# A change to a kernel

A Trainium2 kernel in raw Bass. Each change is traced through the code before it is run; then its result is given, and at the end why.

## The inputs

From the reference program:

~~~python
D_MODEL = 1024
BATCH = 1
SEQ = 1024
DEPTH = 2
CTX_LEN = 256
GRID_W = 64
MIX_W = D_MODEL
FOURIER_W = MIX_W // 4
FOURIER_GROUPS = 4
FOURIER_GD = FOURIER_W // FOURIER_GROUPS
POOL_W = MIX_W // 4
POOL_WINDOWS = (2, 4, 8, 16)
POOL_GD = POOL_W // len(POOL_WINDOWS)
ATTN_W = MIX_W - FOURIER_W - POOL_W
QK_DIM = 64
V_DIM = 2 * QK_DIM
N_HEADS = ATTN_W // V_DIM
QK_W = N_HEADS * 2 * QK_DIM
Q_BLOCK = 128
ROPE_THETA = 10000.0
EPS = 1e-6
A_OFF = 0
B_OFF = A_OFF + FOURIER_W
Q_OFF = B_OFF + POOL_W
K_OFF = Q_OFF + QK_W
V_OFF = K_OFF + QK_W
G_OFF = V_OFF + ATTN_W
IN_W = G_OFF + MIX_W
DEPTH_2 = 1
CHUNK = 64
SUB = 16
N_SUB = CHUNK // SUB
A_HEADS = 8
A_DK = 128
A_KEY = A_HEADS * A_DK
A_DV = D_MODEL // A_HEADS
B_HEADS = 4
B_KEY = D_MODEL // 2
B_DK = B_KEY // B_HEADS
B_DV = D_MODEL // B_HEADS
B_RANK = 16
B_GATE_NORM = 16.0
C_HEADS = 8
C_DK = 128
C_KEY = C_HEADS * C_DK
C_DV = D_MODEL // C_HEADS
C_CONV = 4
C_QKV = 2 * C_KEY + D_MODEL
D_FF = 4 * D_MODEL
def setup_inputs(seed=0):
    out = dict(first_inputs(seed))
    for name, value in second_inputs(seed + 1).items():
        if name != "x":
            out[name + "_2"] = value
    return out
def setup_inputs(seed=0):
    import zlib
    import numpy as np
    out = dict(_drawn_inputs(seed))
    spreads = {}
    factors = {'qk_norm_g': 8.0, 'lam_vecs': 2.81, 'subln_g': 3.789}
    for name, (base, spread) in spreads.items():
        noise = np.random.default_rng([zlib.crc32(name.encode()), seed]).standard_normal(out[name].shape)
        drawn = base * np.exp(spread * noise) if base else spread * noise
        out[name] = jnp.asarray(drawn.astype(out[name].dtype))
    for name, factor in factors.items():
        out[name] = (out[name] * factor).astype(out[name].dtype)
    return out
~~~

## The kernel

This version passes the check below. Parts that the changes do not touch are left out, as marked.

~~~python
from contextlib import ExitStack, contextmanager
import math
import concourse.bass as bass
import concourse.mybir as mybir
F32 = mybir.dt.float32
F32R = mybir.dt.float32r
ALU = mybir.AluOpType
ACT = mybir.ActivationFunctionType
AX = mybir.AxisListType
P = 128
D = 1024
KD = D // P
SEQ, CTX = 1024, 256
NT, NTC = SEQ // P, CTX // P
NTA = NT + NTC
DEPTH = 2
EPS = 1e-6
CH = 512
FW = 256
HEADS, QK, DV = 4, 64, 128
# ... lines 21 to 24 left out
FF = 4096
CK = 128
NCK = SEQ // CK
LEVELS = 7
# ... lines 29 to 41 left out
    before = nc.snapshot_sems()
# ... lines 43 to 45 left out
def modulations(C):
    nc, ins = C.nc, C.ins
# ... lines 48 to 50 left out
    with ExitStack() as st:
        sb = lambda n, s: st.enter_context(nc.sbuf_tensor(f"m_{n}", s, F32))
        sem = lambda n: nc.alloc_semaphore(f"m_{n}")
# ... lines 54 to 63 left out
        ps = st.enter_context(nc.psum_tensor("m_ps", [P, NB, CH], F32))
# ... lines 65 to 133 left out
        def _(act):
# ... lines 135 to 139 left out
            act.copy(C.narrow_hi[:], narrow[:]).then_inc(s_hi, 1)
        @block.tensor
        def _(pe):
            def turn(l):
                pe.wait_ge(s_ev, NCH * l + 4)
                if l == 0:
                    pe.wait_ge(s_id, 16)
                for j in range(16):
                    mm = pe.transpose(psT[:, l, j, :], mrow[:, l, j * P:(j + 1) * P], C.ident[0:2, 0:2])
                mm.then_inc(s_T, 1)
# ... lines 150 to 198 left out
def norm_transpose(C, tag, segs, first_loads):
    nc = C.nc
    with ExitStack() as st:
        sb = lambda n, s: st.enter_context(nc.sbuf_tensor(f"{tag}_{n}", s, F32))
        sem = lambda n: nc.alloc_semaphore(f"{tag}_{n}")
# ... lines 204 to 208 left out
        pt = st.enter_context(nc.psum_tensor(f"{tag}_pt", [P, 2, KD, P], F32))
# ... lines 210 to 227 left out
        def _(act):
            act.sem_inc(s_eA, 2)
            for (t0, m, r), n0 in zip(segs, bases):
                with act.Fori(0, m // 2) as i:
# ... lines 232 to 236 left out
                    for b in range(2):
# ... lines 238 to 243 left out
                        act.copy(part(C.hi, 0, t0 + 2 * i + b), full[:, b, 0:KD // 2]).then_inc(s_eA, 1)
# ... lines 245 to 292 left out
def norm_project(C, tag, x_in, norms, segs, gains=()):
    nc, ins = C.nc, C.ins
    NB = 8
    SG = 4
    KH = KD // 2
    with ExitStack() as st:
        sb = lambda n, s, dt=F32: st.enter_context(nc.sbuf_tensor(f"{tag}_{n}", s, dt))
        sem = lambda n: nc.alloc_semaphore(f"{tag}_{n}")
# ... lines 301 to 311 left out
        ps = st.enter_context(nc.psum_tensor(f"{tag}_ps", [P, NB, CH], F32))
# ... lines 313 to 320 left out
        s_st = [sem(f"stored{q}") for q in range(SG)]
# ... lines 322 to 340 left out
            per = len(s["tiles"]) if s["kind"] == "token" else 2 * (CH // P)
# ... lines 342 to 351 left out
        def _(pe):
# ... lines 353 to 358 left out
                            t = s["tiles"][j]
# ... lines 360 to 365 left out
            def turn(i):
                pe.wait_ge(s_xs, i + 1)
                if i > 0:
                    pe.wait_ge(s_pA, i)
                    pe.wait_ge(s_pD, i)
                for k in range(KD):
                    mm = pe.transpose(pt[:, k, :], xs[:, i % 2, k * P:(k + 1) * P], C.ident[:])
                mm.then_inc(s_T, 1)
# ... lines 374 to 436 left out
        def wait_taken(eng, s, i, u):
            gp = s["group"] * s["per"]
            eng.wait_ge(s_mm, s["n0"] + gp * i + u + 1)
            eng.wait_ge(s_st[u % SG], 16 * (s["n0"] // SG + (gp // SG) * i + u // SG + 1))
        @block.scalar
        def _(act):
            act.sem_inc(s_eA, NB // 2)
            def split(kh, c):
                act.wait_ge(s_raw[kh], 16 * (c + 1))
                act.copy(wh[:, kh], raw[:, kh]).then_inc(s_wh[kh], 1)
            def take(s, i, u):
                wait_taken(act, s, i, u)
                act.activation(stg[:, u % SG, :], ps[:, u, :], s["act"] or ACT.Copy, scale=0.5 if s["act"] == ACT.Tanh else 1.0).then_inc(s_eA if u % 2 == 0 else s_eD, 1)
# ... lines 450 to 456 left out
            def shape(i):
# ... lines 458 to 466 left out
                act.copy(part(C.hi, 0, t), full[:, i % 2, 0:KH]).then_inc(s_hA, 1)
# ... lines 468 to 478 left out
        def _(pool):
# ... lines 480 to 493 left out
            if gains:
                pool.wait_ge(s_on, 16 * len(gains))
# ... lines 496 to 545 left out
        def _(sp):
            for q in range(SG):
                sp.sem_inc(s_st[q], 16)
# ... lines 549 to 567 left out
            def step(s, i, b, target, chunk):
# ... lines 569 to 572 left out
                for j in range(s["per"]):
# ... lines 574 to 580 left out
                        t = s["tiles"][j]
# ... lines 582 to 585 left out
                    sp.dma_start(dst, stg[:, u % SG, :]).then_inc(s_st[u % SG], 16)
# ... lines 587 to 589 left out
            for q, s in enumerate(plan):
# ... lines 591 to 598 left out
            for q in range(SG):
                sp.wait_ge(s_st[q], 16 * (total // SG + 1))
def prepare(C, l):
    nc, ins = C.nc, C.ins
    last = l == DEPTH - 1
    tiles = NT if last else NTA
    NR = 3
    with ExitStack() as st:
# ... lines 607 to 613 stand in the diff
        wfb = sb("wfb", [P, 2, P])
# ... lines 615 to 621 stand in the diff
        rs = sb("rs", [P, 2, 16])
        nrm = sb("nrm", [P, 2, 2 * 512])
        t1 = sb("t1", [P, 2 * 512])
        gq = sb("gq", [P, 2, QK])
        cg = sb("cg", [P, 2, NT, QK])
        sg = sb("sg", [P, 2, NT, QK])
        ps = st.enter_context(nc.psum_tensor(f"f{l}_ps", [P, 8, CH], F32))
# ... lines 629 to 635 stand in the diff
        s_sq = sem("qk_squared")
        s_ms = sem("qk_sums")
        s_rs = sem("qk_rs")
# ... lines 639 to 642 left out
        s_ab = sem("ab_loaded")
        s_tab = sem("tables_loaded")
        s_z = sem("diagonals_zeroed")
        s_wd = sem("diagonals_loaded")
        s_wp = sem("w_pool_scaled")
        s_dft = [sem(f"dft_loaded{b}") for b in range(2)]
        s_dftc = sem("context_dft_loaded")
        s_g = sem("G_product")
        s_gc = sem("G_ready")
        s_y = sem("token_dft")
        s_yc = sem("token_dft_taken")
        s_p = sem("windows_done")
# ... lines 655 to 663 stand in the diff
        def _(sp):
            def load_qk(n):
                if n >= NR:
# ... lines 667 to 682 stand in the diff
                sp.dma_start(wfb[o:o + QK, g // 2, o:o + QK], ins["w_fourier"][l, g]).then_inc(s_wd, 16)
                sp.dma_start(wpb[o:o + QK, g // 2, o:o + QK], ins["w_pool"][l, g]).then_inc(s_wd, 16)
            sp.dma_start(gq[:].rearrange("p a b -> p (a b)"),
                         ins["qk_norm_g"][l].rearrange("a b -> (a b)").partition_broadcast(P)).then_inc(s_rope, 16)
            for q in range(2):
                for w in range(2):
                    sp.dma_start((cg, sg)[q][:, w], ins["t_rope"][q].rearrange("(t p) n -> p t n", p=P)).then_inc(s_rope, 16)
# ... lines 690 to 707 stand in the diff
                pe.wait_ge(s_n, n + 1)
                if n >= 2:
                    pe.wait_ge(s_tk, n - 1)
                for c in range(cols(n)[0] // P, 8):
# ... lines 712 to 724 stand in the diff
                pe.wait_ge(s_yc, UX + d - 1)
                for k in range(NTC):
                    mm = pe.matmul(py(d)[:, 0:CTX], ab[:, NT + k, c * P:(c + 1) * P], dftc[:, g, k, :], start=(k == 0), stop=(k == NTC - 1))
                mm.then_inc(s_y, 1)
            def windows(t):
# ... lines 730 to 735 stand in the diff
                    near += [(t - 1, 3)] * (t > a) + [(t + 1, 4)] * (t < z)
                    o = QK * (g % 2)
                    for q, (src, kind) in enumerate(near):
# ... lines 739 to 787 stand in the diff
                a, z = cols(n)
                act.wait_ge(s_raw[n % NR], 16 * (n // NR + 1))
                if n >= 2:
                    act.wait_ge(s_ms, n - 1)
                act.activation(sq[:, n % 2, a:z], raw[:, n % NR, a:z], ACT.Square).then_inc(s_sq, 1)
            def take_qk(n):
                act.wait_ge(s_T, n + 1)
                if cols(n)[0] == 0:
# ... lines 796 to 836 stand in the diff
            pool.memset(wpb[:], 0.0).then_inc(s_z, 1)
            def roots(n):
# ... lines 839 to 847 stand in the diff
                roots(n)
        @block.vector
        def _(dve):
# ... lines 851 to 899 left out
            for n in range(NTA):
                normed(n)
                if n + 2 < NTA:
                    sums(n + 2)
def attention_out(C, l, x_in, x_out):
    nc, ins = C.nc, C.ins
    SCALE = QK ** -0.5
    lam_init = 0.8 - 0.6 * math.exp(-0.3 * l)
    tiles = NT if l == DEPTH - 1 else NTA
    U = HEADS * tiles
    with ExitStack() as st:
        sb = lambda n, s: st.enter_context(nc.sbuf_tensor(f"a{l}_{n}", s, F32))
        sem = lambda n: nc.alloc_semaphore(f"a{l}_{n}")
        pr = sb("pr", [P, 2, 2, SEQ + CTX])
        df = sb("df", [P, SEQ + CTX])
        pT = sb("pT", [P, NTA, P])
# ... lines 916 to 918 left out
        sm = sb("sm", [P, 2, 2, 2])
        ri = sb("ri", [P, 2, 6])
        ms_ = sb("minus_scale", [P, 1])
# ... lines 922 to 927 stand in the diff
        sub = sb("sub", [P, DV])
        y = sb("y", [P, D])
        yT = sb("yT", [P, 2, KD, P])
# ... lines 931 to 933 left out
        ps = st.enter_context(nc.psum_tensor(f"a{l}_ps", [P, 8, CH], F32))
        scx = lambda m: ps[:, 2 * m:2 * m + 2, :].rearrange("p a b -> p (a b)")
        scc = lambda m: ps[:, 4, m * CTX:(m + 1) * CTX]
        tp = lambda r: ps[:, 5 + r, :]
        po = ps[:, 7, :]
        s_w = sem("w_loaded")
# ... lines 940 to 945 stand in the diff
        s_c = sem("first_map_context_done")
        s_s0 = sem("first_map_scores_done")
        s_s = sem("scores_done")
# ... lines 949 to 951 left out
        s_t = sem("turned")
        s_tc = sem("turned_taken")
        s_o = sem("pv_done")
        s_oc = sem("pv_taken")
# ... lines 956 to 958 left out
        s_y = sem("y_ready")
# ... lines 960 to 964 left out
        keys = lambda t: (0, NTA) if t < NT else (NT, NTC)
        batches = lambda t: [(i, min(4, keys(t)[1] - i)) for i in range(0, keys(t)[1], 4)]
        ring_T, ring_y, at = [0] * U, [0] * tiles, 0
        for n in range(HEADS * (tiles + 2)):
            t, h = unit(n)
            if h == 2 and 0 <= t - 1 < tiles:
                ring_y[t - 1] = at
                at += 2
            if n < U:
                ring_T[n] = at
                at += len(batches(t))
        def out_piece(t, h):
            return {3: (t - 1, 0, 0), 0: (t - 2, 0, 1), 1: (t - 2, 1, 0), 2: (t - 2, 1, 1)}[h]
        @block.sync
        def _(sp):
            def load(t):
# ... lines 981 to 986 stand in the diff
                sp.dma_start(xt[:, t % 2, :], x_in(t)).then_inc(s_x[t % 2], 16)
            def store_x(t):
                sp.wait_ge(s_xu, t + 1)
# ... lines 990 to 998 left out
            for t in range(tiles):
                if t + 2 < tiles:
                    load(t + 2)
                store_x(t)
                if t + 2 < tiles:
                    load_x(t + 2)
            for b in range(2):
                sp.wait_ge(s_xs[b], 16 * (tiles // 2))
        @block.tensor
        def _(pe):
            def scores(n):
# ... lines 1010 to 1012 left out
                lhs = lambda m: C.qT[m * QK:(m + 1) * QK, h, t * P:(t + 1) * P]
                rhs = lambda m, a, z: C.kT[m * QK:(m + 1) * QK, h, a:z]
                pe.matmul(scc(0), lhs(0), rhs(0, SEQ, SEQ + CTX), start=True, stop=True).then_inc(s_c, 1)
# ... lines 1016 to 1021 left out
                pe.matmul(scc(1), lhs(1), rhs(1, SEQ, SEQ + CTX), start=True, stop=True).then_inc(s_s, 1)
            def turn_y(t):
                pe.wait_ge(s_y, t + 1)
                for r in range(2):
                    if r == 0:
                        pe.wait_ge(s_tc, ring_y[t])
                    else:
                        pe.wait_ge(s_oc, min(U, HEADS * (t + 1) + 2))
# ... lines 1030 to 1032 left out
            def turn_probs(n, q):
# ... lines 1034 to 1037 left out
                turned = h == 2 and t >= 1
                if q == 0:
                    pe.wait_ge(s_d, n + 1)
                    if n > 0:
                        pe.wait_ge(s_tc, ring_T[n] - 1 if turned else ring_T[n])
                if q == 1 and n > 0:
                    pe.wait_ge(s_tc if turned else s_oc, ring_T[n] if turned else n)
# ... lines 1045 to 1049 left out
            def values(n):
# ... lines 1051 to 1053 left out
                if n > 0:
                    pe.wait_ge(s_oc, n)
# ... lines 1056 to 1058 left out
                mm.then_inc(s_o, 1)
# ... lines 1060 to 1088 left out
        def _(act):
# ... lines 1090 to 1101 left out
            def take_probs(n, q):
                first, count = batches(unit(n)[0])[q]
                act.wait_ge(s_t, ring_T[n] + q + 1)
                act.copy(pT[:, first:first + count, :].rearrange("p a b -> p (a b)"), tp(q % 2)[:, 0:count * P]).then_inc(s_tc, 1)
            def take_y(t):
                for r in range(2):
# ... lines 1108 to 1110 left out
                    act.copy(yT[:, t % 2, 4 * r:4 * r + 4, :].rearrange("p a b -> p (a b)"), tp(r)).then_inc(s_tc, 1)
            def silu(t):
                act.wait_ge(s_g[t % 2], 16 * (t // 2 + 1))
# ... lines 1114 to 1132 left out
        def _(dve):
# ... lines 1134 to 1153 left out
            def combine(n):
# ... lines 1155 to 1168 left out
                dve.scalar_tensor_tensor(df[:, 0:nk * P], pr[:, b, 1, z], ri[:, b, 2:3], pr[:, b, 0, z],
                                         ALU.mult, ALU.add).then_inc(s_d, 1)
            def take(n):
                t, h = unit(n)
                dve.wait_ge(s_o, n + 1)
                dve.tensor_scalar(oa[:, t % 2, h * DV:(h + 1) * DV], tp(1)[:, 0:P], ri[:, n % 2, 0:1], None, ALU.mult).then_inc(s_oc, 1)
# ... lines 1175 to 1178 left out
                dve.tensor_reduce(ms[:, t % 2, :], sq[:].rearrange("p (h n) -> p h n", h=HEADS), AX.X, ALU.add).then_inc(s_ms, 1)
            def gated(t):
                b = t % 2
# ... lines 1182 to 1188 stand in the diff
                dve.wait_ge(s_rs, t + 1)
                for h in range(HEADS):
                    c = slice(2 * FW + h * DV, 2 * FW + (h + 1) * DV)
                    e = dve.scalar_tensor_tensor(y[:, c], oa[:, b, h * DV:(h + 1) * DV], rs[:, b, h:h + 1], g[:, b, c],
                                                 ALU.mult, ALU.mult)
                e.then_inc(s_y, 1)
            def update(t, half):
# ... lines 1196 to 1199 left out
                dve.tensor_tensor(up[:], po, gate[:, 0 if t < NT else 1, c], ALU.mult).then_inc(s_up, 1)
# ... lines 1201 to 1208 left out
            for n in range(HEADS * (tiles + 2)):
# ... lines 1210 to 1229 left out
def small_projections(C):
    nc, ins = C.nc, C.ins
    BH = B_HEADS
    with ExitStack() as st:
        sb = lambda n, s: st.enter_context(nc.sbuf_tensor(f"s_{n}", s, F32))
        sem = lambda n: nc.alloc_semaphore(f"s_{n}")
        low = sb("low", [2 * RANK, SEQ])
        pl = st.enter_context(nc.psum_tensor("s_pl", [P, 2, CH], F32))
        pc = st.enter_context(nc.psum_tensor("s_pc", [P, NT, 2 * RANK], F32))
        pg = st.enter_context(nc.psum_tensor("s_pg", [P, 4, CH], F32))
# ... lines 1240 to 1242 left out
        s_g = sem("logits_done")
# ... lines 1244 to 1247 left out
        def _(pe):
# ... lines 1249 to 1254 left out
            for h in range(2):
                pe.wait_ge(s_lc, h + 1)
                for c in range(BH):
# ... lines 1258 to 1260 left out
                    pe.matmul(pg[:, c, :], C.wg[:, c * P:(c + 1) * P], low[0:RANK, h * CH:(h + 1) * CH],
                              start=True, stop=True).then_inc(s_g, 1)
# ... lines 1263 to 1268 left out
        def _(act):
            for h in range(2):
                for c in range(0, BH, 2):
                    act.wait_ge(s_g, BH * h + c + 1)
                    act.activation(C.gk[:, c, h * CH:(h + 1) * CH], pg[:, c, :], ACT.Identity, bias=C.bg[:, c:c + 1]).then_inc(s_gA, 1)
        @block.vector
        def _(dve):
# ... lines 1276 to 1278 left out
            for h in range(2):
                for c in range(1, BH, 2):
                    dve.wait_ge(s_g, BH * h + c + 1)
# ... lines 1282 to 1285 left out
def gated_linear(C):
    nc, ins = C.nc, C.ins
# ... lines 1288 to 1293 left out
    HALF = (LEVELS + 1) // 2
# ... lines 1295 to 1302 left out
    with ExitStack() as st:
        sb = lambda n, s: st.enter_context(nc.sbuf_tensor(f"g_{n}", s, F32))
        sem = lambda n: nc.alloc_semaphore(f"g_{n}")
# ... lines 1306 to 1318 left out
        S = sb("S", [P, 2, VB])
# ... lines 1320 to 1325 left out
        po = st.enter_context(nc.psum_tensor("g_po", [P, 2, CH], F32))
        pS = st.enter_context(nc.psum_tensor("g_pS", [P, CH], F32))
        s_tab = sem("tables_loaded")
        s_z = [sem(f"logits_loaded{b}") for b in range(2)]
# ... lines 1330 to 1342 left out
        s_o = sem("o_done")
        s_oc = sem("o_taken")
# ... lines 1345 to 1348 left out
        s_st = [sem(f"head_stored{b}") for b in range(2)]
        block = st.enter_context(nc.Block())
        at = lambda m: (m // NCK, m % NCK)
        upd = lambda m: UPD * (m // NCK) + m % NCK
        @block.sync
        def _(sp):
# ... lines 1355 to 1362 left out
            def load_z(n):
                sp.dma_start(z[:, n % 2, :], C.pt_dram[T_AF + n * P:T_AF + (n + 1) * P, :]).then_inc(s_z[n % 2], 16)
# ... lines 1365 to 1368 left out
            def store(n):
                dv = width(n)
                o_dram, j = (C.o_dram[0], n) if first(n) else (C.o_dram[1], n - A_HEADS)
                sp.wait_ge(s_on, n + 1)
                sp.dma_start(o_dram[:, j * dv:(j + 1) * dv].rearrange("(c p) n -> p c n", p=P),
                             o[:, n % 2, :, 0:dv]).then_inc(s_st[n % 2], 16)
            load_z(0)
            load(0)
            sp.dma_start(restart[:], ins["t_restart"]).then_inc(s_tab, 16)
            sp.dma_start(masks[:], ins["t_levels"]).then_inc(s_tab, 16)
# ... lines 1379 to 1382 left out
            for m in range(M):
# ... lines 1384 to 1390 left out
                if c == NCK - 1 and n + 2 < H:
                    sp.wait_ge(s_o, m + 1)
# ... lines 1393 to 1396 left out
            for b in range(2):
                sp.wait_ge(s_st[b], 16 * (H // 2))
        @block.scalar
        def _(act):
            def prepare(p, s):
                n, c0, c1 = parts[p]
                b, t, GS = n % 2, slice(c0 * CK, c1 * CK), 1.0 if first(n) else 1.0 / 16.0
                if s == 0:
                    if first(n):
                        act.wait_ge(s_z[b], 16 * (n // 2 + 1))
# ... lines 1407 to 1419 left out
                elif s == 2:
                    act.wait_ge(s_b, p + 1)
                    act.activation(el[:, b, c0:c1], bb[:, b].rearrange("p (c t) -> p c t", c=NCK)[:, c0:c1, CK - 1], ACT.Exp, scale=GS)
                    act.activation(X[:, b, LEVELS, t], bb[:, b, t], ACT.Exp, scale=GS).then_inc(s_exp, 1)
                else:
                    lev = LEVELS + 1 if s == 3 else s - 4
                    act.wait_ge(s_sub, (LEVELS + 1) * p + s - 2)
                    act.activation(X[:, b, lev, t], X[:, b, lev, t], ACT.Exp, scale=GS).then_inc(s_exp, 1)
            def take_k(m):
                act.wait_ge(s_kT, upd(m) + 1)
                act.copy(kd[:, m % 2], pk[:, 0:CK]).then_inc(s_kc, 1)
# ... lines 1431 to 1445 left out
            for m in range(M):
# ... lines 1447 to 1449 left out
                act.wait_ge(s_o, m + 1)
                if c == 0 and n >= 2:
                    act.wait_ge(s_st[n % 2], 16 * (n // 2))
                dv = width(n)
                act.activation(sq[:, m % 2, 0:dv], po[:, m % 2, 0:dv], ACT.Square, accum_out=ss[:, n % 2, c:c + 1])
                act.copy(o[:, n % 2, c, 0:dv], po[:, m % 2, 0:dv]).then_inc(s_oc, 1)
# ... lines 1456 to 1467 left out
        def _(dve):
            dve.wait_ge(s_tab, 32)
# ... lines 1470 to 1500 left out
            def mask(m):
                dve.wait_ge(s_A, m + 1)
                if m >= 2:
                    dve.wait_ge(s_o, m - 1)
                if first(at(m)[0]):
                    dve.tensor_tensor(am[:, m % 2], pa[:, m % 2], masks[:], ALU.mult).then_inc(s_am, 1)
                else:
                    dve.tensor_tensor(am[:, m % 2], pa[:, m % 2], masks[:], ALU.mult)
                    dve.drain()
                    dve.tensor_tensor(am[:, m % 2, 0:HALF], am[:, m % 2, 0:HALF], am[:, m % 2, HALF:2 * HALF], ALU.add).then_inc(s_am, 1)
# ... lines 1511 to 1538 left out
        def _(pool):
            def roots(n):
                pool.wait_ge(s_oc, NCK * (n + 1))
# ... lines 1542 to 1562 left out
        def _(pe):
# ... lines 1564 to 1578 left out
            for m in range(M):
# ... lines 1580 to 1590 left out
                if m >= 2:
                    pe.wait_ge(s_oc, m - 1)
# ... lines 1593 to 1600 left out
                mm.then_inc(s_o, 1)
def merge_out(C):
    nc, ins = C.nc, C.ins
    br = [N_AG, N_BG, N_CG]
    NJ = len(br)
    with ExitStack() as st:
        sb = lambda n, s: st.enter_context(nc.sbuf_tensor(f"y_{n}", s, F32))
        sem = lambda n: nc.alloc_semaphore(f"y_{n}")
# ... lines 1609 to 1618 left out
        pt = st.enter_context(nc.psum_tensor("y_pt", [P, 2, KD, P], F32))
        po = st.enter_context(nc.psum_tensor("y_po", [P, 2, 2, CH], F32))
# ... lines 1621 to 1623 left out
        s_y = sem("y_ready")
        s_T = sem("y_transposed")
        s_Tc = sem("yT_taken")
        s_o = sem("product_done")
# ... lines 1628 to 1632 left out
        def _(sp):
# ... lines 1634 to 1644 left out
            for t in range(NT):
                load_x(t)
                if t + 2 < NT:
                    sp.wait_ge(s_y, t + 1)
                    load(t + 2)
        @block.scalar
        def _(act):
            def take(t):
                if t >= 2:
                    act.wait_ge(s_o, 2 * (t - 1))
                act.wait_ge(s_T, t + 1)
                act.copy(yT[:, t % 2], pt[:, t % 2]).then_inc(s_Tc, 1)
            take(0)
            for t in range(NT):
                if t + 1 < NT:
                    take(t + 1)
                act.wait_ge(s_o, 2 * t + 2)
# ... lines 1662 to 1704 left out
        def _(pe):
            def turn(t):
                pe.wait_ge(s_y, t + 1)
                if t >= 2:
                    pe.wait_ge(s_Tc, t - 1)
                for k in range(KD):
                    mm = pe.transpose(pt[:, t % 2, k, :], y[:, t % 2, k * P:(k + 1) * P], C.ident[:])
                mm.then_inc(s_T, 1)
# ... lines 1713 to 1726 left out
def gated_delta(C):
    nc, ins = C.nc, C.ins
    H = C_HEADS
    NL = 2 * (LEVELS - 1)
    with ExitStack() as st:
        sb = lambda n, s: st.enter_context(nc.sbuf_tensor(f"d_{n}", s, F32))
        sem = lambda n: nc.alloc_semaphore(f"d_{n}")
# ... lines 1734 to 1736 left out
        turned = sb("turned", [P, LEVELS + 1, CK])
# ... lines 1738 to 1766 left out
        S = sb("S", [P, 2, CK])
# ... lines 1768 to 1772 left out
        ps = st.enter_context(nc.psum_tensor("d_ps", [P, 8, CH], F32))
# ... lines 1774 to 1780 left out
        s_st = [sem(f"head_stored{b}") for b in range(2)]
# ... lines 1782 to 1963 left out
        def _(dve):
# ... lines 1965 to 2056 left out
            for h in range(H):
# ... lines 2058 to 2064 left out
                for lev in range(1, LEVELS):
                    for hf in range(2):
                        dve.wait_ge(s["P"], NL * h + 2 * (lev - 1) + hf + 1)
                        dve.tensor_tensor(Pm[:, 4 * hf:4 * hf + 4], ps[:, 4 + hf].rearrange("p (c t) -> p c t", t=CK),
                                          turned[:, lev].unsqueeze(1).to_broadcast([P, 4, CK]), ALU.mult).then_inc(s["P_taken"], 1)
# ... lines 2070 to 2259 left out
def mlp(C, half, out):
    nc, ins = C.nc, C.ins
    FT = FF // P
    UC = FF // CH
# ... lines 2264 to 2266 left out
    with ExitStack() as st:
        sb = lambda n, s, dt=F32: st.enter_context(nc.sbuf_tensor(f"u{half}_{n}", s, dt))
        sem = lambda n: nc.alloc_semaphore(f"u{half}_{n}")
# ... lines 2270 to 2280 left out
        ps = st.enter_context(nc.psum_tensor(f"u{half}_ps", [P, 8, CH], F32))
        s_tab = sem("post_loaded")
# ... lines 2283 to 2288 left out
        s_r = sem("relu_ready")
# ... lines 2290 to 2299 left out
        def _(sp):
# ... lines 2301 to 2303 left out
            sp.dma_start(post[:], ins["ln_mlp_post_2"][0].partition_broadcast(P)).then_inc(s_tab, 16)
# ... lines 2305 to 2308 left out
            with sp.Fori(0, DL // 2) as i:
                for b in range(2):
                    sp.wait_ge(s_wl[b], UC + i)
# ... lines 2312 to 2324 left out
        def _(pe):
            pe.sem_inc(s_r, 8)
            with pe.Fori(0, UC // 2) as i:
                for a in range(2):
                    for kh in range(2):
                        pe.wait_ge(s_wl[kh], 2 * i + a + 1)
                        for c in range(4):
                            q = 4 * a + c
                            if kh == 0:
                                pe.wait_ge(s_r, 8 * i + q + 1)
# ... lines 2335 to 2343 left out
            pe.wait_ge(s_r, FT + 8)
            def down(i, first, last):
                for x in range(4):
                    b, k = x // 2, x % 2
                    if k == 0:
                        pe.wait_ge(s_wl[b], UC + i + 1)
# ... lines 2350 to 2390 left out
        def _(act):
            def weights(b, count):
                act.wait_ge(s_raw[b], 16 * count)
                act.copy(wh[:, b], raw[:, b]).then_inc(s_wh[b], 1)
            def take(n, q):
                act.wait_ge(s_up, n + 1)
                act.wait_ge(s_rf, n + 1)
                act.activation(r[:, q % 2], ps[:, q], ACT.Relu).then_inc(s_r, 1)
            def hidden(f, b):
                act.copy(uh[:, b], uT[:, ds(f, 1), :].rearrange("p a b -> p (a b)")).then_inc(s_uh, 1)
# ... lines 2401 to 2412 left out
        def _(dve):
# ... lines 2414 to 2417 left out
            def take(n, q):
                dve.wait_ge(s_r, n + 9)
# ... lines 2420 to 2426 left out
            dve.wait_ge(s_tab, 16)
# ... lines 2428 to 2434 left out
def second_block(C, out, x_in):
    nc, ins = C.nc, C.ins
    C.pt_dram = nc.dram_tensor("pt_dram", (T_C + 3 * D, SEQ), F32, kind="Internal").ap()
    C.pn_dram = nc.dram_tensor("pn_dram", (SEQ, N_M + 3 * D), F32, kind="Internal").ap()
    C.o_dram = [nc.dram_tensor(f"o{b}_dram", (SEQ, D), F32, kind="Internal").ap() for b in "abc"]
    with ExitStack() as s2:
        sb = lambda n, shape, dt=F32, k=s2: k.enter_context(nc.sbuf_tensor(n, shape, dt))
        spare = sb("spare", [P, KD * D])
        C.gk = spare[:, 0:B_HEADS * SEQ].rearrange("p (h t) -> p h t", h=B_HEADS)
        C.normed = spare[:, B_HEADS * SEQ:].rearrange("p (b c n) -> p b c n", b=2, c=NCK)
        C.relu = spare[:, KD * CH:KD * CH + 2 * CH].rearrange("p (b n) -> p b n", b=2)
        C.w_out = spare[:].rearrange("p (k n) -> p k n", k=KD)
        C.raw = spare[:, 0:KD * CH].rearrange("p (b n) -> p b n", b=2)
        C.ab = sb("ab2", [P, NT, 2 * C_HEADS])
        C.post = spare[:, KD * CH + 2 * CH:KD * CH + 2 * CH + D]
        with fresh_semaphores(nc):
            with ExitStack() as s3:
# ... lines 2452 to 2456 left out
                pt, pn = C.pt_dram, C.pn_dram
# ... lines 2458 to 2472 left out
        with fresh_semaphores(nc):
            C.s_raw = [[nc.alloc_semaphore(f"u{half}_raw{b}_loaded") for b in range(2)] for half in range(2)]
            C.s_out = nc.alloc_semaphore("rows_stored")
            C.scale = C.mlp_scale
# ... lines 2477 to 2482 left out
def tables():
    import numpy as np
    f = np.float32
    out = {"t_ident": np.eye(P, dtype=f)}
    for name, n in (("t_dft_x", SEQ), ("t_dft_c", CTX)):
        jk = np.outer(np.arange(n), np.arange(n)) % n
        ang = 2 * np.pi * jk / n
        out[name] = (np.stack([np.cos(ang), np.sin(ang)]) / np.sqrt(n)).astype(f)
    ang = 2 * np.pi * (np.outer(np.arange(QK), np.arange(QK)) % QK) / QK
    chan = np.zeros((2, P, P))
    for o in (0, QK):
# ... lines 2494 to 2499 stand in the diff
        full = np.zeros((L, L))
        for t in range(L):
            a, b = max(t - w // 2, 0), min(t + w - w // 2 - 1, L - 1)
            full[a:b + 1, t] = 1.0 / (b - a + 1)
        full -= np.eye(L)
        for kind, (r, c) in enumerate(((0, 0), (1, 1), (3, 3), (0, 1), (1, 0))):
            band[:, kind, g, :] = full[r * P:(r + 1) * P, c * P:(c + 1) * P]
    out["t_band"] = band.astype(f)
    t = np.arange(SEQ)
    half = QK // 2
    inv = (10000.0 ** (-np.arange(0, half, 2, dtype=f) / half)).astype(f)
    r, c = (t // 64).astype(f)[:, None] * inv, (t % 64).astype(f)[:, None] * inv
    ang = np.concatenate([r, r, c, c], axis=1).astype(np.float64)
    sign = np.tile(np.repeat([-1.0, 1.0], QK // 4), 2)
    out["t_rope"] = np.stack([np.cos(ang), np.sin(ang) * sign]).astype(f)
    i = np.arange(CK)
    lv = np.zeros((CK, LEVELS + 1, CK))
# ... lines 2517 to 2527 left out
def build(nc, ins, out):
    C = Shared()
    C.nc, C.ins = nc, ins
    C.x_dram = [nc.dram_tensor(f"x{l}_dram", (SEQ + CTX, D), F32, kind="Internal").ap() for l in range(DEPTH)]
# ... lines 2532 to 2536 left out
    C.p_dram = nc.dram_tensor("p_dram", (SEQ + CTX, INW), F32, kind="Internal").ap()
    with ExitStack() as st:
        sb = lambda n, s, k=st: k.enter_context(nc.sbuf_tensor(n, s, F32))
        C.ident = sb("ident", [P, P])
        C.minus_half = sb("minus_half", [P, 16])
        C.n_eps = sb("n_eps", [P, len(NORMED), 16])
        C.ones = sb("ones", [P, P])
        C.shifts = [sb(f"shift{l}", [P, 2, KD]) for l in range(DEPTH)]
        C.scales = [sb(f"scale{l}", [P, 2, KD]) for l in range(DEPTH)]
        C.neglams = [sb(f"neglam{l}", [P, 16])[:, 0:1] for l in range(DEPTH)]
        C.zero_shift = sb("zero_shift", [P, 2, KD])
        C.mix_scale = sb("mix_scale", [P, 2, KD])
        C.mlp_scale = sb("mlp_scale", [P, 2, KD])
        C.bg = sb("bg", [P, 16])
# ... lines 2551 to 2556 stand in the diff
        for l in range(DEPTH):
            last = l == DEPTH - 1
            C.shift, C.scale, C.neglam = C.shifts[l], C.scales[l], C.neglams[l]
            with fresh_semaphores(nc):
                with ExitStack() as s2:
                    C.hi = s2.enter_context(nc.sbuf_tensor(f"hi{l}", [P, KD, SEQ + CTX], F32R))
                    C.lo = s2.enter_context(nc.sbuf_tensor(f"lo{l}", [P, KD, SEQ + CTX], F32R))
                    w = ins["w_in"][l]
                    c = slice(K0, G0) if last else slice(0, INW)
                    norm_project(C, f"p{l}", x_of[l], [(0, NT, 0), (NT, NTC, 1)], [
# ... lines 2567 to 2573 stand in the diff
                    C.v_sb = sb(f"v{l}", [P, NTA, 512], s1)
                    attention_out(C, l, x_of[l], x_of[l + 1])
        second_block(C, out, x_of[DEPTH])
# ... lines 2577 to 2581 left out
def kernel(**inputs):
    import numpy as np
    import concourse.bacc as bacc
    from concourse.bass_utils import run_bass_kernel_spmd
    arrays = {n: np.ascontiguousarray(inputs[n]) for n in _INS}
    arrays.update(tables())
    nc = bacc.Bacc("TRN2", target_bir_lowering=False, num_devices=1)
    ins = {n: nc.dram_tensor(n, a.shape, F32, kind="ExternalInput").ap() for n, a in arrays.items()}
    out = nc.dram_tensor("out", (1, SEQ, D), F32, kind="ExternalOutput").ap()
# ... lines 2591 to 2593 left out
~~~

## The check

Each version is built for the chip and then run in the instruction-level simulator with its race detector on. The run must end, and the outputs must be finite and agree with the reference within bounds. A version can fail by a data race, a semaphore race, a deadlock, NaN or inf, wrong values, a read of memory that it has not written, or a refusal by the build. The simulator fills memory that was never written with NaN and refuses most reads of bytes that still belong to an earlier tile.

## Change 1, to the kernel above

~~~diff
--- before.py
+++ after.py
@@ -607,7 +607,13 @@
         sb = lambda n, s: st.enter_context(nc.sbuf_tensor(f"f{l}_{n}", s, F32))
         sem = lambda n: nc.alloc_semaphore(f"f{l}_{n}")
         ab = sb("ab", [P, tiles, 2 * FW])
+        mixf = sb("mixf", [P, tiles, 2 * FW])
         dft = sb("dft", [P, 2, NT, CH])
+        nyq = sb("nyq", [P, 1])
+        flip = sb("flip", [P, P])
+        G1n = sb("G1n", [P, 2, P])
+        ytx = sb("ytx", [P, 2, 2, CH + 1])
+        rev = sb("rev", [P, 2, FW])
         dftc = sb("dftc", [P, 2, NTC, CTX])
         chan = sb("chan", [P, 2, P])
         band = sb("band", [P, 5, 4, P])
@@ -615,7 +621,7 @@
         wpb = sb("wpb", [P, 2, P])
         psc = sb("psc", [P, 2, P])
         G = sb("G", [P, 2, 2, P])
-        yt = sb("yt", [P, 2, 2, tiles * P])
+        ytc = sb("ytc", [P, 2, 2, CTX])
         raw = sb("raw", [P, NR, 2 * 512])
         sq = sb("sq", [P, 2, 2 * 512])
         ss = sb("ss", [P, 2, 16])
@@ -629,7 +635,9 @@
         py = lambda d: ps[:, d % 2, :]
         pg = ps[:, 2, :].rearrange("p (g c n) -> p g c n", g=2, c=2)
         pp = lambda t: ps[:, 2 + t % 2, 0:2 * P].rearrange("p (c n) -> p c n", c=2)
-        po = lambda t: ps[:, 2 + t % 2, :]
+        po = lambda t: ps[:, 2 + at[t] % 2, :]
+        pn = lambda c: ps[:, 2 + c, 0:1]
+        pr = lambda t: ps[:, t % 2, 0:FW]
         pt = lambda n: ps[:, 4 + 2 * (n % 2):6 + 2 * (n % 2), :].rearrange("p b (k n) -> p (b k) n", n=P)
         s_rope = sem("rope_loaded")
         s_raw = [sem(f"qk_loaded{b}") for b in range(NR)]
@@ -655,9 +663,15 @@
         s_pc = sem("windows_taken")
         s_o = sem("branch_out")
         s_oc = sem("branch_out_taken")
+        s_r = sem("turned_rows")
+        s_rc = sem("turned_rows_taken")
+        s_st = sem("rows_stored")
         block = st.enter_context(nc.Block())
-        order = [(h, g) for h in range(2) for g in range(2)]
-        UX, UC = 8, 0 if last else 4
+        UX, UC = 4, 0 if last else 4
+        HALF = NT // 2
+        outs = [0, 1, 4, 5, 2, 3, 6, 7] + list(range(NT, tiles))
+        at = {t: i for i, t in enumerate(outs)}
+        turned = [4, 5, 6, 7]
         def cols(n):
             return (512, 1024) if n >= NT and last else (0, 1024)
         @block.sync
@@ -667,16 +681,17 @@
                     sp.wait_ge(s_free, n - NR + 1)
                 a, z = cols(n)
                 sp.dma_start(raw[:, n % NR, a:z], C.p_dram[n * P:(n + 1) * P, Q0 + a:Q0 + z]).then_inc(s_raw[n % NR], 16)
-            def load_dft(q):
-                h, g = order[q]
-                if q >= 2:
-                    sp.wait_ge(s_y, 2 * (q - 1))
-                sp.dma_start(dft[:, q % 2], ins["t_dft_x"][g].rearrange("(k p) n -> p k n", p=P)[:, :, h * CH:(h + 1) * CH]).then_inc(s_dft[q % 2], 16)
+            def load_dft(g):
+                sp.dma_start(dft[:, g], ins["t_dft_x"][g].rearrange("(k p) n -> p k n", p=P)[:, :, 0:CH]).then_inc(s_dft[g], 16)
+            def store(t):
+                sp.wait_ge(s_oc, at[t] + 1)
+                sp.dma_start(C.mix_dram[t * P:(t + 1) * P, :], mixf[:, t, :]).then_inc(s_st, 16)
             load_qk(0)
             sp.dma_start(ab[:], C.p_dram[0:tiles * P, 0:2 * FW].rearrange("(t p) n -> p t n", p=P)).then_inc(s_ab, 16)
             load_dft(0)
             load_qk(1)
             sp.dma_start(chan[:], ins["t_chan"].rearrange("g p n -> p g n")).then_inc(s_tab, 16)
+            sp.dma_start(nyq[:], ins["t_nyq"]).then_inc(s_ab, 16)
             sp.wait_ge(s_z, 2)
             for g in range(4):
                 o = QK * (g % 2)
@@ -690,18 +705,16 @@
             load_qk(2)
             load_dft(1)
             sp.dma_start(band[:], ins["t_band"]).then_inc(s_tab, 16)
+            sp.dma_start(flip[:], ins["t_flip"]).then_inc(s_tab, 16)
             sp.dma_start(psc[:].rearrange("p a b -> p (a b)"), ins["pool_scale"][l].partition_broadcast(P)).then_inc(s_tab, 16)
             if not last:
                 for g in range(2):
                     sp.dma_start(dftc[:, g], ins["t_dft_c"][g].rearrange("(k p) n -> p k n", p=P)).then_inc(s_dftc, 16)
-            load_qk(3)
-            load_qk(4)
-            load_dft(2)
-            load_qk(5)
-            load_qk(6)
-            load_dft(3)
-            for n in range(7, NTA):
+            for n in range(3, NTA):
                 load_qk(n)
+            for t in outs:
+                store(t)
+            sp.wait_ge(s_st, 16 * tiles)
         @block.tensor
         def _(pe):
             def turn(n):
@@ -712,13 +725,15 @@
                     mm = pe.transpose(pt(n)[:, c, :], nrm[:, n % 2, c * P:(c + 1) * P], C.ident[:])
                 mm.then_inc(s_T, 1)
             def token_dft(d):
-                q, c = d // 2, d % 2
+                g, c = d // 2, d % 2
                 if c == 0:
-                    pe.wait_ge(s_dft[q % 2], 16 * (q // 2 + 1))
+                    pe.wait_ge(s_dft[g], 16)
                 if d >= 2:
                     pe.wait_ge(s_yc, d - 1)
                 for k in range(NT):
-                    mm = pe.matmul(py(d), ab[:, k, c * P:(c + 1) * P], dft[:, q % 2, k, :], start=(k == 0), stop=(k == NT - 1))
+                    mm = pe.matmul(py(d), ab[:, k, c * P:(c + 1) * P], dft[:, g, k, :], start=(k == 0), stop=(k == NT - 1))
+                    if g == 0:
+                        mm = pe.matmul(pn(c), ab[:, k, c * P:(c + 1) * P], nyq[:], start=(k == 0), stop=(k == NT - 1))
                 mm.then_inc(s_y, 1)
             def context_dft(d):
                 g, c = d // 2, d % 2
@@ -730,6 +745,8 @@
                 pe.wait_ge(s_gc, 1)
                 if t >= 2:
                     pe.wait_ge(s_pc, t - 1)
+                elif t == 1:
+                    pe.wait_ge(s_yc, 2)
                 a, z = (0, NT - 1) if t < NT else (NT, NTA - 1)
                 for g in range(4):
                     near = [(t, 0 if t == a else 2 if t == z else 1)]
@@ -739,49 +756,81 @@
                         mm = pe.matmul(pp(t)[o:o + QK, g // 2, :], ab[:, src, FW + g * QK:FW + (g + 1) * QK], band[:, kind, g, :],
                                        start=(q == 0), stop=(q == len(near) - 1))
                 mm.then_inc(s_p, 1)
+            def from_columns(out, lhs, factors):
+                for c in range(2):
+                    for g in range(2):
+                        mm = pe.matmul(out[:, c * P:(c + 1) * P], lhs(g, c), factors[g](c), start=(g == 0), stop=(g == 1))
+                return mm
+            plain = (lambda c: G[:, 0, c, :], lambda c: G[:, 1, c, :])
+            negated = (lambda c: G[:, 0, c, :], lambda c: G1n[:, c, :])
+            def turned_rows(t):
+                i = turned.index(t)
+                if i == 0:
+                    pe.wait_ge(s_z, 3)
+                    pe.wait_ge(s_yc, UX + UC)
+                elif i >= 2:
+                    pe.wait_ge(s_rc, i - 1)
+                k = SEQ - (t + 1) * P + 1
+                from_columns(pr(t), lambda g, c: ytx[:, g, c, k:k + P], negated).then_inc(s_r, 1)
             def branch_out(t):
-                if t < 2:
+                n = at[t]
+                if n < 2:
                     pe.wait_ge(s_pc, tiles)
                 else:
-                    pe.wait_ge(s_oc, t - 1)
+                    pe.wait_ge(s_oc, n - 1)
+                if t in turned:
+                    pe.wait_ge(s_rc, turned.index(t) + 1)
+                    pe.matmul(po(t)[:, 0:FW], flip[:], rev[:, t % 2, :], start=True, stop=True)
+                elif t < NT:
+                    from_columns(po(t), lambda g, c: ytx[:, g, c, t * P:(t + 1) * P], plain)
+                else:
+                    from_columns(po(t), lambda g, c: ytc[:, g, c, (t - NT) * P:(t - NT + 1) * P], plain)
                 for c in range(2):
-                    for g in range(2):
-                        pe.matmul(po(t)[:, c * P:(c + 1) * P], yt[:, g, c, t * P:(t + 1) * P], G[:, g, c, :],
-                                  start=(g == 0), stop=(g == 1))
-                for c in range(2):
-                    mm = pe.matmul(po(t)[:, FW + c * P:FW + (c + 1) * P], C.mixf[:, t, FW + c * P:FW + (c + 1) * P], wpb[:, c, :],
+                    mm = pe.matmul(po(t)[:, FW + c * P:FW + (c + 1) * P], mixf[:, t, FW + c * P:FW + (c + 1) * P], wpb[:, c, :],
                                    start=True, stop=True)
                 mm.then_inc(s_o, 1)
-            def gains():
-                pe.wait_ge(s_tab, 48)
-                pe.wait_ge(s_wd, 16 * 8)
-                for g in range(2):
-                    for c in range(2):
-                        mm = pe.matmul(pg[:, g, c, :], chan[:, g, :], wfb[:, c, :], start=True, stop=True)
-                mm.then_inc(s_g, 1)
-            pe.wait_ge(s_ab, 16)
-            for d in range(UX):
-                token_dft(d)
-                if d == 3:
-                    gains()
-                if d >= 1:
-                    turn(d - 1)
-            for t in range(NT):
+            pe.wait_ge(s_ab, 32)
+            token_dft(0)
+            token_dft(1)
+            turn(0)
+            token_dft(2)
+            turn(1)
+            token_dft(3)
+            pe.wait_ge(s_tab, 64)
+            pe.wait_ge(s_wd, 16 * 8)
+            pe.wait_ge(s_yc, 2)
+            for g in range(2):
+                for c in range(2):
+                    mm = pe.matmul(pg[:, g, c, :], chan[:, g, :], wfb[:, c, :], start=True, stop=True)
+            mm.then_inc(s_g, 1)
+            turn(2)
+            for t in range(4):
                 windows(t)
-            turn(UX - 1)
+            turn(3)
+            for t in range(4, NT):
+                windows(t)
+            turn(4)
             if not last:
                 pe.wait_ge(s_dftc, 32)
                 for d in range(UC):
                     context_dft(d)
                 for t in range(NT, NTA):
                     windows(t)
-            turn(UX)
+            turned_rows(4)
+            turned_rows(5)
+            turn(5)
             pe.wait_ge(s_wp, 1)
-            pe.wait_ge(s_yc, UX + UC)
-            for t in range(tiles):
+            for t in outs[0:4]:
                 branch_out(t)
-                if t == 3:
-                    turn(UX + 1)
+            turned_rows(6)
+            turned_rows(7)
+            for t in outs[4:6]:
+                branch_out(t)
+            turn(6)
+            for t in outs[6:]:
+                branch_out(t)
+            for n in range(7, NTA):
+                turn(n)
         @block.scalar
         def _(act):
             def squares(n):
@@ -796,41 +845,66 @@
                     act.copy(C.qT[:, :, n * P:(n + 1) * P], pt(n)[:, 0:4, :])
                 act.copy(C.kT[:, :, n * P:(n + 1) * P], pt(n)[:, 4:8, :]).then_inc(s_tk, 1)
             def take_dft(d):
-                (h, g), c = order[d // 2], d % 2
+                g, c = d // 2, d % 2
                 act.wait_ge(s_y, d + 1)
-                act.copy(yt[:, g, c, h * CH:(h + 1) * CH], py(d)).then_inc(s_yc, 1)
+                if g == 0:
+                    act.copy(ytx[:, g, c, CH:CH + 1], pn(c))
+                act.copy(ytx[:, g, c, 0:CH], py(d)).then_inc(s_yc, 1)
             def take_context_dft(d):
                 g, c = d // 2, d % 2
                 act.wait_ge(s_y, UX + d + 1)
-                act.copy(yt[:, g, c, SEQ:SEQ + CTX], py(d)[:, 0:CTX]).then_inc(s_yc, 1)
+                act.copy(ytc[:, g, c, :], py(d)[:, 0:CTX]).then_inc(s_yc, 1)
             def take_windows(t):
                 act.wait_ge(s_p, t + 1)
-                act.copy(C.mixf[:, t, FW:].rearrange("p (c n) -> p c n", c=2), pp(t)).then_inc(s_pc, 1)
+                act.copy(mixf[:, t, FW:].rearrange("p (c n) -> p c n", c=2), pp(t)).then_inc(s_pc, 1)
+            def take_turned(t):
+                act.wait_ge(s_r, turned.index(t) + 1)
+                if t >= 6:
+                    act.wait_ge(s_o, at[t - 2] + 1)
+                act.copy(rev[:, t % 2, :], pr(t)).then_inc(s_rc, 1)
             def take_out(t):
-                act.wait_ge(s_o, t + 1)
-                act.copy(C.mixf[:, t, :], po(t)).then_inc(s_oc, 1)
-            squares(0)
-            squares(1)
-            for d in range(UX):
-                squares(d + 2)
-                take_dft(d)
-                if d == 3:
-                    act.wait_ge(s_g, 1)
-                    act.copy(G[:], pg).then_inc(s_gc, 1)
-                if d >= 1:
-                    take_qk(d - 1)
-            for t in range(NT):
+                act.wait_ge(s_o, at[t] + 1)
+                act.copy(mixf[:, t, :], po(t)).then_inc(s_oc, 1)
+            def prepared(n):
+                if n + 3 < NTA:
+                    squares(n + 3)
+                take_qk(n)
+            for n in range(3):
+                squares(n)
+            take_dft(0)
+            take_dft(1)
+            prepared(0)
+            take_dft(2)
+            prepared(1)
+            take_dft(3)
+            act.wait_ge(s_g, 1)
+            act.activation(G1n[:], pg[:, 1], ACT.Copy, scale=-1.0)
+            act.copy(G[:], pg).then_inc(s_gc, 1)
+            prepared(2)
+            for t in range(4):
                 take_windows(t)
-            take_qk(UX - 1)
+            prepared(3)
+            for t in range(4, NT):
+                take_windows(t)
+            prepared(4)
             for d in range(UC):
                 take_context_dft(d)
             for t in range(NT, tiles):
                 take_windows(t)
-            take_qk(UX)
-            for t in range(tiles):
+            take_turned(4)
+            take_turned(5)
+            prepared(5)
+            for t in outs[0:4]:
                 take_out(t)
-                if t == 3:
-                    take_qk(UX + 1)
+            take_turned(6)
+            take_turned(7)
+            for t in outs[4:6]:
+                take_out(t)
+            prepared(6)
+            for t in outs[6:]:
+                take_out(t)
+            for n in range(7, NTA):
+                take_qk(n)
         @block.gpsimd
         def _(pool):
             pool.memset(wfb[:], 0.0).then_inc(s_z, 1)
@@ -839,9 +913,10 @@
                 a, z = cols(n)
                 pool.wait_ge(s_ms, n + 1)
                 inverse_root(C, pool, rs[:, n % 2, a // QK:z // QK], ss[:, n % 2, a // QK:z // QK], QK).then_inc(s_rs, 1)
+            pool.memset(ytx[:, 1, :, CH:CH + 1], 0.0).then_inc(s_z, 1)
             for n in range(2):
                 roots(n)
-            pool.wait_ge(s_tab, 48)
+            pool.wait_ge(s_tab, 64)
             pool.wait_ge(s_wd, 16 * 8)
             pool.tensor_tensor(wpb[:], wpb[:], psc[:], ALU.mult).then_inc(s_wp, 1)
             for n in range(2, NTA):
@@ -922,6 +997,7 @@
         oa = sb("oa", [P, 2, HEADS * DV])
         w = sb("w", [P, KD, D])
         g = sb("g", [P, 2, D])
+        mix = sb("mix", [P, 2, 2 * FW])
         sq = sb("sq", [P, HEADS * DV])
         ms = sb("ms", [P, 2, HEADS])
         rs = sb("rs", [P, 2, HEADS])
@@ -940,6 +1016,7 @@
         s_sub = sem("subln_loaded")
         s_gate = sem("mod_gates_loaded")
         s_g = [sem(f"gate_loaded{b}") for b in range(2)]
+        s_mix = [sem(f"branches_loaded{b}") for b in range(2)]
         s_x = [sem(f"x_loaded{b}") for b in range(2)]
         s_xs = [sem(f"x_stored{b}") for b in range(2)]
         s_v = sem("v_loaded")
@@ -981,6 +1058,7 @@
                 if t >= 2:
                     sp.wait_ge(s_y, t - 1)
                 sp.dma_start(g[:, t % 2, :], C.p_dram[t * P:(t + 1) * P, G0:INW]).then_inc(s_g[t % 2], 16)
+                sp.dma_start(mix[:, t % 2, :], C.mix_dram[t * P:(t + 1) * P, :]).then_inc(s_mix[t % 2], 16)
             def load_x(t):
                 if t >= 2:
                     sp.wait_ge(s_xs[t % 2], 16 * (t // 2))
@@ -1182,7 +1260,8 @@
                 dve.wait_ge(s_sg, t + 1)
                 if t > 0:
                     dve.wait_ge(s_t, ring_y[t - 1] + 2)
-                dve.tensor_tensor(y[:, 0:2 * FW], C.mixf[:, t, :], g[:, b, 0:2 * FW], ALU.mult)
+                dve.wait_ge(s_mix[b], 16 * (t // 2 + 1))
+                dve.tensor_tensor(y[:, 0:2 * FW], mix[:, b, :], g[:, b, 0:2 * FW], ALU.mult)
                 s = g[:, b, 2 * FW:D].rearrange("p (h n) -> p h n", h=HEADS)
                 dve.tensor_tensor(s, s, sub[:].unsqueeze(1).to_broadcast([P, HEADS, DV]), ALU.mult)
                 dve.drain()
@@ -2494,6 +2573,8 @@
         chan[0, o:o + QK, o:o + QK] = np.cos(ang) / np.sqrt(QK)
         chan[1, o:o + QK, o:o + QK] = -np.sin(ang) / np.sqrt(QK)
     out["t_chan"] = chan.astype(f)
+    out["t_nyq"] = ((1.0 - 2.0 * (np.arange(P) % 2)) / np.sqrt(SEQ)).astype(f)[:, None]
+    out["t_flip"] = np.ascontiguousarray(np.eye(P, dtype=f)[::-1])
     band = np.zeros((P, 5, 4, P))
     L = 4 * P
     for g, w in enumerate(WINDOWS):
@@ -2551,6 +2632,7 @@
         C.wg = sb("wg", [RANK, B_HEADS * P])
         C.narrow_hi = st.enter_context(nc.sbuf_tensor("narrow_hi", [P, KD, 2 * RANK], F32R))
         C.narrow_lo = st.enter_context(nc.sbuf_tensor("narrow_lo", [P, KD, 2 * RANK], F32R))
+        C.mix_dram = nc.dram_tensor("mix_dram", (SEQ + CTX, 2 * FW), F32, kind="Internal").ap()
         C.gate_dram = [nc.dram_tensor(f"gate{l}_dram", (2, D), F32, kind="Internal").ap() for l in range(DEPTH)]
         with fresh_semaphores(nc):
             modulations(C)
@@ -2567,7 +2649,6 @@
                                          dict(w=w, out=C.p_dram, kind="token", tiles=range(NT)),
                                          dict(w=w[:, c], out=C.p_dram[:, c], kind="token", tiles=range(NT, NTA))])
                 with ExitStack() as s1:
-                    C.mixf = sb(f"mixf{l}", [P, NTA, 2 * FW], s1)
                     C.qT = sb(f"qT{l}", [P, HEADS, SEQ + CTX], s1)
                     C.kT = sb(f"kT{l}", [P, HEADS, SEQ + CTX], s1)
                     prepare(C, l)
~~~

### Trace

1. Hunks in order.
- `prepare` buffers: new `mixf`, `nyq`, `flip`, `G1n`, `ytx`, `rev`, `ytc`; `yt` goes.
- PSUM views: `po` indexed by `at[t]` (banks 2, 3), `pn(c)` bank 2+c column 0, `pr(t)` bank t%2.
- New semaphores `s_r`, `s_rc`, `s_st`; `UX` 8 to 4; `outs`, `at`, `turned`.
- SP: two DFT half loads, `nyq` on `s_ab`, `flip` on `s_tab`, stores to `mix_dram`.
- PE: Nyquist column, `turned_rows`, reordered `branch_out` and `turn`.
- ACT: `G1n`, `take_turned`, `prepared`. Pool: third `s_z` increment, `s_tab` 64.
- `attention_out`: `mix`, `s_mix`, loads, DVE read. Tables `t_nyq`, `t_flip`; `C.mix_dram`; `C.mixf` removed.

2. Space. In `prepare` for l=0, `mixf` is 10*2048 = 20480 bytes, the same as the removed `C.mixf`. `yt` frees 20480; the additions are 4096 + 8208 + 2048 + 1024 + 512 + 4 = 15892. The total shrinks. `attention_out` loses 20480 and gains 4096. Closed.

3. Is the mirrored DFT right? For output row t*128+j the mirror index is 1024-t*128-j. `k = SEQ - (t + 1) * P + 1` gives 385 for t=4 (columns 385..512, inside width 513) and 1 for t=7 (columns 1..128). Row i of `rev` holds index k+i. The anti-identity `flip` sends i to 127-i, which gives index 1024-t*128-j. Cosine is even and sine odd, so `G1n` = -G[:,1] is the right factor. Values agree.

4. Column 512. cos(pi*j)/sqrt(1024) is (-1)^j/32. Since 128 is even, the sign depends only on the partition, which is `t_nyq`. The sine column is exactly 0 and comes from `pool.memset(ytx[:, 1, :, CH:CH+1], 0.0)`. PE waits `s_z` 3 before `turned_rows(4)`. ACT writes the cosine column with `act.copy(ytx[:, g, c, CH:CH+1], pn(c))`, and its next copy carries `s_yc`; ScalarE is strict FIFO by the Trainium skill's TensorE page. All of row 512 has a writer.

5. Does interleaving `py` and `pn` spoil accumulation? For d=0 the banks are 0 and 2, for d=1 they are 1 and 3. The Trainium skill's PSUM page says `first_mm` clears only the output's own bank, so the groups stay separate. The last instruction for g=0 is the `pn` matmul, and it carries `s_y`. Matmuls complete in program order, so `py` is finished too. The [P,1] moving operand is an ordinary one-column fp32 SBUF operand.

6. Reuse of banks 2 and 3. `pg` takes bank 2 after `pe.wait_ge(s_yc, 2)`, so `pn(0)` has been taken. ACT makes `G1n` and then `G` with `s_gc`; `windows(0)` waits for `s_gc`. `windows(1)` enters bank 3 after `s_yc` 2, which covers `pn(1)`. Windows from t=2 wait `s_pc` t-1.

7. Bank 0/1 reuse. `token_dft(2)` waits `s_yc` 1 and `token_dft(3)` waits 2. `context_dft(0)` waits 4+0-1 = 3, `context_dft(3)` waits 6. `turned_rows(4)` waits 8 (4 in the last layer), freeing both banks for t=4 and t=5. t=6 waits `s_rc` 1 for bank 0, t=7 waits 2 for bank 1. Each reader has finished.

8. `rev` slots. `branch_out(4)` waits `s_rc` 1, `branch_out(5)` waits 2, 6 waits 3, 7 waits 4. `take_turned(6)` overwrites slot 0 after `s_o` at[4]+1 = 3; `take_turned(7)` overwrites slot 1 after 4. The `s_o` increment is on the last matmul of each `branch_out`, after the flip matmul has read the slot. Closed by `act.wait_ge(s_o, at[t - 2] + 1)`.

9. Output order: 0,1,4,5,2,3,6,7 and then 8,9. PE and ACT both follow it. n=0 and n=1 wait `s_pc` tiles; n=2 (t=4, bank 2) waits `s_oc` 1; n=5 (t=3, bank 3) waits 4; n=9 waits 8. `mixf[:, t, FW..]` was written by `take_windows`, is read by PE, and is overwritten by `take_out` only after `s_o` at[t]+1. The Fourier half fills `po` columns 0..255 and the pool half 256..511, so the whole-bank copy reads only written words. `ytc` is read only for t=8, 9, where the context DFT ran.

10. Shared semaphores. `s_ab` receives `ab` and `nyq`, total 32, and PE waits 32. `s_tab` receives `chan`, `band`, `flip`, `psc`, total 64; PE and Pool both wait 64. A partial count could mix DMAs, but both waits are at the full total. `s_dft[g]` has one load each. SP's `s_z` wait of 2 precedes the third increment on the same Pool stream, so the third cannot stand in for the second. `s_st` is waited only at 16*tiles, the full total.

11. Can the new QK order deadlock? The DVE body of `normed` is left out, so its waits are taken only from the names: `rs`, free `nrm` slot, `s_free`.
- ACT start: `squares(2)` needs `s_ms` 1, given by `sums(0)`; `load_qk(2)` waits on Pool's first two memsets only.
- `prepared(0)`: `squares(3)` needs load 3, hence `s_free` 1 and `normed(0)`, independent of `take_qk(0)`.
- `prepared(2)`: `squares(5)` needs `s_ms` 4 and `normed(2)`. Pool's `roots(2)` follows `s_tab` 64; `psc` is queued before load 3, so it arrives. `turn(0)` frees the `nrm` slot after two token DFTs.
- `prepared(4)`: `squares(7)` needs `s_free` 5, so `normed(4)` and `turn(2)`, which PE issues before the windows.
- `prepared(6)`: `squares(9)` needs `s_free` 7, so `normed(6)` and `turn(4)`, both before the outputs. PE then does `turn(6)` with `s_tk` 5.
- The tail turns 7, 8, 9 need `s_tk` 6, 7, 8, given by `take_qk` of 5, 6 and 7.
PE and ACT sequences match item for item: windows 0..3, turn 3, windows 4..7, turn 4, context, turned 4 and 5, turn 5, outputs. No cycle is visible.

12. Do SP's stores hold anything back? They follow load 9, whose `s_free` 7 does not need a store. Each `store(t)` waits `s_oc` at[t]+1 in the same order as the increments. `sp.wait_ge(s_st, 16 * tiles)` makes the DRAM data land and `mixf` free before the block ends. Nothing else in the block waits for the stores.

13. `attention_out`. `load(t)` for t>=2 waits `s_y` t-1, which `gated(t-2)` raises after its `mix` read and a drain. DVE waits `s_mix[b]` 16*(t//2+1): 16 for t=0 and t=1, 32 for t=2. Load t+2 starts only after tile t was consumed, so two loads never fill one count. Rows 0..tiles*128 were stored by `prepare` of the same layer. In layer 1 the `mix_dram` writes follow layer 0's reads, all of which DVE waited for.

14. Names. The closure `po` uses `at` after its definition; `order` and `dft` slot reuse are gone from all printed users. Tables pass through `arrays.update(tables())`, so `t_nyq` (128,1) and `t_flip` (128,128) become inputs. Whether a left-out line still names `C.mixf` cannot be seen; the printed readers are all converted.

15. Weighing. No fault is met on the printed lines. The riskiest new access is the one-column Nyquist sum in banks 2 and 3, shared with `pg` and the windows, closed by `pe.wait_ge(s_yc, 2)`. Next is the `rev` slot reuse, closed by step 8. The remaining doubt is DVE's hidden waits under the new turn order. The forecast is that the version passes.

Verdict before the run: it passes the check (chance of passing: 87 in 100).

### Result

The version passed the check. It also gave the right result on a Trainium2 chip.

## Why change 1 passed

A near version failed with a data race:

~~~text
PsumBankConflict: PSUM bank conflict (core 0): Activation READ(f0_ps) and the earlier PE WRITE(f0_ps) both use PSUM bank 3, partitions 0-31, and nothing orders them: the earlier instruction is PE instruction #1672 and engine Activation is only synchronized with PE instructions through #1664.
Prior Instruction I-1917 :  PE Matmult out=[dt.float32@f0_ps_set+1537:[[4096, 128], [1, 1]]] in=[dt.float32@f0_nyq_set:[[1, 128], [1, 1]], dt.float32@f0_ab_set+1664:[[5120, 128], [1, 128]]] start_tensor_calc=False stop_tensor_calc=False tile_size=(128, 128) tile_position=(0, 0) 
[cut]
~~~

From that version to this one:

~~~diff
--- before.py
+++ after.py
@@ -637,5 +637,5 @@
         pp = lambda t: ps[:, 2 + t % 2, 0:2 * P].rearrange("p (c n) -> p c n", c=2)
         po = lambda t: ps[:, 2 + at[t] % 2, :]
-        pn = lambda c: ps[:, 3, c:c + 1]
+        pn = lambda c: ps[:, 2 + c, 0:1]
         pr = lambda t: ps[:, t % 2, 0:FW]
         pt = lambda n: ps[:, 4 + 2 * (n % 2):6 + 2 * (n % 2), :].rearrange("p b (k n) -> p (b k) n", n=P)
@@ -799,4 +799,5 @@
             pe.wait_ge(s_tab, 64)
             pe.wait_ge(s_wd, 16 * 8)
+            pe.wait_ge(s_yc, 2)
             for g in range(2):
                 for c in range(2):
~~~

The weak point is the Nyquist column. In `token_dft`, PE writes `pn(c)` beside `py(d)`, and `take_dft(0)` reads `pn(0)` while PE may already be in `token_dft(1)`, which waits for nothing from ACT. The Trainium skill's PSUM page says two engines on one bank and quadrant collide even at different addresses. What keeps it right is `pn = lambda c: ps[:, 2 + c, 0:1]`: ACT reads bank 2 while PE writes bank 3, and `py` alternates between banks 0 and 1.

The near version had `ps[:, 3, c:c + 1]`. The message's write at `f0_ps_set+1537` is 3*512+1, so bank 3, column 1, which is `pn(1)`. Its weight offset 1664 is 3*512+128, so k=3, c=1. ACT is synchronized through #1664, and #1672 is eight matmuls later, the second of the pair at k=3 if #1664 ends d=0. The reader is likely `act.copy` of `pn(0)`.

The added `pe.wait_ge(s_yc, 2)` states the order before `pg` reuses bank 2, but PE has already waited for `s_yc` 2 in `token_dft(3)` (`d - 1` = 2). A version with the new view and without that line was not run.

The trace in hindsight. The forecast was right. Step 5 decided it by placing d=0 in banks 0 and 2 and d=1 in 1 and 3, but used this only for `first_mm`; no step tested ACT's read of `pn(0)` against PE's write of `pn(1)`. Step 15 credits `pe.wait_ge(s_yc, 2)` for the sharing with `pg` and the windows; that order holds, but `token_dft(3)` already waits for 2. The step leaves out the other risk, ACT's read of `pn(0)` against PE's write of `pn(1)`, which the separate banks in `pn` close. Step 10 is false in "SP's `s_z` wait of 2 precedes the third increment": nothing orders that wait before it; Pool's first two increments precede it. Step 11 rested on left-out DVE waits, step 14 on unseen users of `C.mixf`; the pass settles both doubts.

To carry over. When a change adds a small second PSUM output that one engine reads while PE goes on to the next group, compare banks and quadrants, not columns, between that read and PE's next unwaited write. Before crediting an added wait, check whether an earlier wait on the same engine already reached its value.
